# A change to a kernel

A Trainium2 kernel in raw Bass. Each change is traced through the code before it is run; then its result is given, and at the end why.

## The inputs

From the reference program:

~~~python
D_MODEL = 1024
BATCH = 1
SEQ = 128
DEPTH = 2
DEC_BATCH = 1
DEC_SEQ = 256
PAST_LEN = 128
GRID_W = 64
MOD_CHUNKS = 6
EPS = 1e-6
POOL_WIDTH = D_MODEL // 2
POOL_GROUPS = 4
POOL_GROUP_W = POOL_WIDTH // POOL_GROUPS
POOL_WINDOWS = (2, 4, 8, 16)
N_Q_HEADS = 8
N_KV_HEADS = 2
GQA_GROUP = N_Q_HEADS // N_KV_HEADS
HEAD_DIM = 64
ATTN_WIDTH = N_Q_HEADS * HEAD_DIM
KV_WIDTH = N_KV_HEADS * HEAD_DIM
WINDOW = 128
BLOCK = 128
ROPE_BASE = 10000.0
ATTN_SCALE = HEAD_DIM ** -0.5
SSD_HEADS = 16
SSD_HEADDIM = 64
SSD_INNER = SSD_HEADS * SSD_HEADDIM
SSD_GROUPS = 2
HEADS_PER_GROUP = SSD_HEADS // SSD_GROUPS
D_STATE = 128
CONV_W = 5
CHUNK = 128
CONV_CH = SSD_INNER + 2 * SSD_GROUPS * D_STATE
N_BRANCH = 3
D_FF = 4 * D_MODEL
IN_SIZES = (POOL_WIDTH, ATTN_WIDTH, KV_WIDTH, KV_WIDTH, SSD_INNER, CONV_CH, 2 * SSD_HEADS, N_BRANCH * D_MODEL)
IN_COLS = sum(IN_SIZES)
kernel_name = "hybrid_pool_swa_ssd_prefix_dit_step"
~~~

The reference program's inputs, by name, type and shape:

~~~text
x_prompt: float32 [1, 128, 1024]
x_sample: float32 [1, 256, 1024]
cache_k: float32 [1, 2, 128, 2, 64]
cache_v: float32 [1, 2, 128, 2, 64]
state_ssd: float32 [1, 2, 2, 16, 64, 128]
c: float32 [1, 1024]
c_ctx: float32 [1024]
w_mod: float32 [2, 1024, 6144]
b_mod: float32 [2, 6144]
norm1_g: float32 [2, 1024]
norm2_g: float32 [2, 1024]
w_in: float32 [2, 1024, 6944]
pool_w: float32 [2, 4, 128, 128]
pool_scale: float32 [2, 512]
w_pool_o: float32 [2, 512, 1024]
q_norm_g: float32 [2, 64]
k_norm_g: float32 [2, 64]
attn_sink: float32 [2, 8]
w_attn_o: float32 [2, 512, 1024]
conv_w: float32 [2, 5, 1536]
conv_b: float32 [2, 1536]
dt_bias: float32 [2, 2, 16]
a_log: float32 [2, 2, 16]
d_skip: float32 [2, 16]
ssd_norm_g: float32 [2, 1024]
w_ssd_o: float32 [2, 1024, 1024]
w_out: float32 [2, 1024, 1024]
w_mlp1: float32 [2, 1024, 4096]
w_mlp2: float32 [2, 4096, 1024]
~~~

## The kernel

This version passes the check below. Parts that the changes do not touch are left out, as marked.

~~~python
from contextlib import ExitStack
import numpy as np
import concourse.bass as bass
from concourse import mybir
F32 = mybir.dt.float32
F32R = mybir.dt.float32r
ALU = mybir.AluOpType
ACT = mybir.ActivationFunctionType
AX_X = mybir.AxisListType.X
P = 128
D = 1024
KT = D // P
DEPTH = 2
# ... lines 14 to 22 left out
NEG = -1e30
GRID_W = 64
ROPE_BASE = 10000.0
SH = 16
HG = 8
INNER = 1024
DFF = 4096
C_POOL, C_Q, C_K, C_Z = 0, 512, 1024, 1280
C_XBC = C_Z + INNER
C_DT = C_XBC + 1536
C_GATE = C_DT + 2 * SH
KVD_COLS = 256 + 2 * SH
WINDOWS = (2, 4, 8, 16)
CONV_W = 5
CPW = 2 + CTX + 2 + LAT + 2
CVW = CTX + 2 + LAT
PPW = 8 + CTX + 8 + LAT + 8
SEG = ((0, CTX), (CTX, T))
STEPS_OF = {"mod1": 1, "mod2": 1, "kvd": 3, "q": 3, "z": 3}
# ... lines 42 to 69 stand in the diff
ORDER = unit_order()
UNIT = {u: n for n, u in enumerate(ORDER)}
RAW = 8
WS = 4
STEP_ENDS, LOADS, SPLIT = [], [], []
_loads = [0] * RAW
for _n, (_l, _name, _i) in enumerate(ORDER):
    STEP_ENDS.append((STEP_ENDS[-1] if _n else 0) + STEPS_OF.get(_name, 2))
    _loads[_n % RAW] += 32 if _name == "kvd" else 16
    LOADS.append(_loads[_n % RAW])
    if _name[0:3] != "mod":
        SPLIT.append(_n)
SPLIT_AT = {u: n for n, u in enumerate(SPLIT)}
def tile_banks():
    banks, used = {}, {0: None, 1: None, 2: None, 3: None}
    lru = [0, 1, 2, 3]
    def claim(tile, among=(0, 1, 2, 3)):
        b = next(x for x in lru if x in among)
        lru.remove(b)
        lru.append(b)
        banks[tile] = (b, used[b])
        used[b] = tile
    free = (0, 1, 2, 3)
    for l, name, i in ORDER:
        if name in ("kvd", "q"):
            if i == 0:
                for t in range(TT):
                    claim((l, name, t), free)
        elif name == "z":
            if i % 4 == 0:
                for t in range(TT):
                    claim((l, name, 3 * (i // 4) + t), free)
        elif name[0:3] == "mod":
            if l == 0 and i == 0:
                claim((l, name, 0), (3,))
                free = (0, 1, 2) if name == "mod2" else free
            if l == 0 and name == "mod2" and i == 31:
                free = (0, 1, 2, 3)
        elif name in ("poa", "pob", "aoa", "aob"):
            for m in range(2):
                claim((l, name, 2 * i + m), free)
        elif i % 2 == 0:
            for m in range(2):
                claim((l, name, i + m), free)
        if name == "gpa" or name == "gpb":
            if name == "gpb" and i in (0, 1, 2, 3):
                claim((l, "pmix", i), free)
    return banks
BANKS = tile_banks()
GATES = {"gpa": 0, "gpb": 1, "gaa": 2, "gab": 3, "gsa": 4, "gsb": 5}
GATED = {"poa": 0, "pob": 1, "aoa": 2, "aob": 3, "so": 4}
CONST = {}
_c = 0
for _name, _n in (("ident", P), ("upper", P), ("lower", P), ("ones", P), ("mask1", P), ("mask2", P),
                  ("rope", 2 * 2 * HD), ("edge", 4 * 16), ("comb", 16), ("eps", 1)):
    CONST[_name] = (_c, _c + _n)
    _c += _n
CONST_COLS = _c
def constants():
# ... lines 129 to 142 left out
    for t in range(2):
        pos = t * P + r
        for half, at in enumerate((pos // GRID_W, pos % GRID_W)):
# ... lines 146 to 151 left out
    for g, w in enumerate(WINDOWS):
# ... lines 153 to 160 left out
def backbone_step(nc, consts, x_prompt, x_sample, cache_k, cache_v, state_ssd, c, c_ctx, w_mod, b_mod, norm1_g,
# ... lines 162 to 184 left out
    with ExitStack() as ctx:
# ... lines 186 to 217 left out
        pcols = sb("pcol", [P, DEPTH, 148])
# ... lines 219 to 221 left out
        modcs = sb("modc", [P, DEPTH, 48, 2])
        coefs = sb("coef", [P, DEPTH, 2, KT, 2])
# ... lines 224 to 329 left out
        def freed(tile):
            l, name, i = tile
            if name == "kvd":
# ... lines 333 to 335 left out
            if name == "xbc":
# ... lines 337 to 339 left out
            if name[0:3] == "mod":
                return modrow_ready, l * 2 + (name == "mod2") + 1
# ... lines 342 to 357 left out
        def _(sp):
# ... lines 359 to 374 left out
            def mod(l, name, i):
                wide(l, name, i, w_mod_r, l * D + (i % 4) * 256, (i // 4 + (4 if name == "mod2" else 0)) * 512)
# ... lines 377 to 383 left out
                                 (rows_a[88:92, :], pscale_r[l * 4:l * 4 + 4, :]),
                                 (rows_a[92:100, :], ssdg_r[l * 8:l * 8 + 8, :]),
                                 (rows_b[:], b_mod_r[l * 48:l * 48 + 48, :])):
                    sp.dma_start(dst, src).then_inc(column_loaded, 16)
            def params_in(l):
                if l:
                    sp.wait_ge(ssd_ready, l * KT)
                for dst, src in ((pw[:], pool_w_r[l * 512:l * 512 + 512, :].rearrange("(g p) d -> p g d", p=P)),
                                 (kvc[:, 0, :], cache_k_r[l * P:l * P + P, :]),
                                 (kvc[:, 1, :], cache_v_r[l * P:l * P + P, :]),
                                 (qg, q_norm_g[l:l + 1, :].to_broadcast([P, 64])),
                                 (kg, k_norm_g[l:l + 1, :].to_broadcast([P, 64])),
                                 (sink, attn_sink[l:l + 1, :].to_broadcast([P, 8])),
                                 (dtb, dtb_r[l:l + 1, :].to_broadcast([P, 32])),
                                 (alog, alog_r[l:l + 1, :].to_broadcast([P, 32])),
                                 (dskip, d_skip[l:l + 1, :].to_broadcast([P, 16]))):
                    sp.dma_start(dst, src).then_inc(param_loaded, 16)
            columns_in(0)
            for i in range(16):
# ... lines 403 to 409 stand in the diff
                    sp.wait_ge(gemm_step, STEP_ENDS[u - RAW])
                    dst = raw[u % RAW].rearrange("p (k n) -> p k n", k=2)
                    src = w_in_r[l * D + kq * 256:l * D + kq * 256 + 256, :].rearrange("(k p) n -> p k n", p=P)
                    sp.dma_start(dst[:, :, 0:256], src[:, :, C_K:C_K + 256]).then_inc(raw_loaded[u % RAW], 16)
                    sp.dma_start(dst[:, :, 256:KVD_COLS], src[:, :, C_DT:C_DT + 32]).then_inc(raw_loaded[u % RAW], 16)
                for kq in range(4):
                    wide(l, "q", kq, w_in_r, l * D + kq * 256, C_Q)
# ... lines 417 to 428 stand in the diff
                    w = w_po_r if name[0] == "p" else w_ao_r
                    tall(l, name, i, w, l * 512, (512 if name[2] == "b" else 0) + i * 256)
                def load_states(g):
                    for e in range(2):
                        a = (l * 2 + e) * 1024 + g * 512
                        sp.dma_start(stage[:, 1 + e, :].rearrange("p (k n) -> p k n", k=4),
                                     state_r[a:a + 512, :].rearrange("(k p) n -> p k n", p=P)).then_inc(state_loaded, 16)
                def store_states(g):
                    for e in range(2):
                        sp.wait_ge(state_staged, (l * 2 + g) * 2 + e + 1)
                        a = (l * 2 + e) * 1024 + g * 512
                        sp.dma_start(new_state_r[a:a + 512, :].rearrange("(k p) n -> p k n", p=P),
                                     stage[:, 1 + e, :].rearrange("p (k n) -> p k n", k=4)).then_inc(state_out, 16)
                rounds = [(gate_unit, name, i) for name, n in POOL_FILL[0:2] for i in range(n)]
# ... lines 443 to 451 stand in the diff
                        sp.dma_start(new_v_r[l * P:l * P + P, :], val[:, 0, :]).then_inc(kv_out, 16)
                for name, n in SSD_FILL:
                    for i in range(n):
                        (gate_unit if name in GATES else out_unit)(name, i)
                    if name == "gaa":
                        sp.wait_ge(pmix_done, l * 4 + 4)
                        load_states(0)
                    if name == "aob":
                        store_states(0)
                        sp.wait_ge(state_out, (l * 2 + 1) * 32)
                        load_states(1)
                for n in range(2):
                    for kq in range(4):
                        wide(l, "z", 4 * n + kq, w_in_r, l * D + kq * 256, C_Z + n * 512)
                for i in range(4):
                    gate_unit("gsb", i)
                store_states(1)
                for name, w in (("so", w_so_r), ("wo", w_out_r)):
                    for b in range(4):
                        for kh in range(2):
                            tall(l, name, 2 * b + kh, w, l * D + kh * 512, b * 256)
                later = []
# ... lines 474 to 483 stand in the diff
                        tall(l, "mlp", j, w_m1_r, l * D + kh * 512, q * 1024 + b * 256)
                    else:
                        tall(l, "mlp", j, w_m2_r, l * DFF + q * 1024 + kh * 512, b * 256)
                    if later and j in MOD_AT:
                        mod(l + 1, *later[MOD_AT[j]])
            sp.wait_ge(state_out, DEPTH * 64)
            sp.wait_ge(kv_out, DEPTH * 32)
            sp.wait_ge(out_staged, KT)
            sp.dma_start(y_prompt.rearrange("b s d -> (b s) d"), xbuf[:, 0, :]).then_inc(out_stored, 16)
            sp.dma_start(y_sample.rearrange("b (t s) d -> s (b t) d", s=P), xbuf[:, 1:3, :]).then_inc(out_stored, 16)
            sp.wait_ge(out_stored, 32)
        @block.tensor
        def _(pe):
            pe.wait_ge(const_loaded, 48)
            nc.tensor.transpose(aux[:, 0:16], crow, ident[0:16, 0:16]).then_inc(ctrans, 1)
            pe.wait_ge(x_loaded, 32)
            for k in range(KT):
                if k >= 4:
# ... lines 502 to 509 left out
            for l in range(DEPTH):
# ... lines 511 to 529 left out
                def gemm_tm(name, i, cols):
                    kq = i % 4
                    uh, ul = (w.rearrange("p (k n) -> p k n", k=2)[:, :, 0:cols] for w in halves(UNIT[l, name, i]))
                    for t in range(TT):
                        tile = (l, name, 3 * (i // 4) + t)
                        dst = (claim(tile) if kq == 0 else bank[BANKS[tile][0]])[:, 0:cols]
                        for k in range(2):
                            a = 2 * kq + k
                            nc.tensor.matmul(dst, ahi[a][:, tm_cols(t)], uh[:, k, :], start=kq == 0 and k == 0, stop=False)
                            nc.tensor.matmul(dst, alo[a][:, tm_cols(t)], uh[:, k, :], start=False, stop=False)
                            ins = nc.tensor.matmul(dst, ahi[a][:, tm_cols(t)], ul[:, k, :], start=False, stop=kq == 3 and k == 1)
                        ins.then_inc(gemm_step, 1)
                def gemm_mod(of, name, i):
                    n, kq = i // 4, i % 4
                    u = UNIT[of, name, i]
                    pe.wait_ge(raw_loaded[u % RAW], LOADS[u])
                    if of:
                        dst = seg_ps[:, name == "mod2", :]
                    else:
                        dst = (claim((of, name, 0)) if i == 0 else bank[BANKS[of, name, 0][0]])[:]
                    w = raw[u % RAW].rearrange("p (k n) -> p k n", k=2)
                    for k in range(2):
                        a = 60 * (2 * kq + k) + 28 - 4 * n
                        at = 32 * ((2 * kq + k) % 4)
                        ins = nc.tensor.matmul(dst[at:at + 32, :], c4[:, a:a + 32], w[:, k, :], start=i < 2,
                                               stop=i >= (14 if name == "mod1" else 30), skip_group_check=True)
                    ins.then_inc(gemm_step, 1)
# ... lines 557 to 561 left out
                                               comb[:, 0:2 * n], start=True, stop=True, skip_group_check=True)
                    ins.then_inc(modcol_done, 1)
                def row_transposes(of):
                    pe.wait_ge(column_loaded, (of + 1) * 7 * 16)
                    nc.tensor.transpose(aux[:, 0:100], rows_a[:], ident[0:100, 0:100])
                    nc.tensor.transpose(aux[:, 100:148], rows_b[:], ident[0:48, 0:48]).then_inc(ptrans, 1)
                def stats(of, norm, k_range):
                    for k in k_range:
                        pe.wait_ge(sq_ready, (of * 2 + norm) * KT + k + 1)
                        nc.tensor.matmul(ybank[:, 0:T], ones, tb[:, k % 2, 0:T], start=k == 0, stop=k == KT - 1)\
                            .then_inc(sq_used, 1)
                if l == 0:
                    row_transposes(0)
                    for i in range(4):
                        gemm_mod(0, "mod1", i)
                    for k in range(KT):
                        stats(0, 0, (k,))
                        gemm_mod(0, "mod1", 4 + k)
                    for i in range(12, 16):
# ... lines 581 to 595 stand in the diff
                        pe.wait_ge(xtm_ready, l * 10 + j - 1)
                    src = tb[:, 2 + j % 2, 0:CVW] if j < 8 else bc_cm[:, j - 8, :]
                    for t, (a, b) in enumerate(CV):
                        ins = nc.tensor.transpose(seg_ps[:, j % 2, tm_cols(t)], src[:, a:b], ident)
                    ins.then_inc(xtm_done, 1)
# ... lines 601 to 615 stand in the diff
                    for hp in range(4):
                        ins = nc.tensor.transpose(qkT_at[t][:, tm_cols(hp)], qk[:, t, tm_cols(hp)], ident)
                    ins.then_inc(qkT_done, 1)
                pe.wait_ge(kdup_ready, l * 4 + 4)
                for kv in range(2):
                    if kv:
                        pe.wait_ge(qkT_ready, l * 5 + 1)
                    for n in range(4):
                        ins = nc.tensor.transpose(qkT_at[3 + kv][:, tm_cols(n)], kdup[:, n, tm_cols(kv)], ident)
                    ins.then_inc(qkT_done, 1)
                pe.wait_ge(qkT_ready, l * 5 + 5)
                pairs = [(t, hp) for t in range(TT) for hp in range(4)]
                def scores(i):
                    t, hp = pairs[i]
                    a, b = (384, 512) if t == 0 else (0, 384)
                    if i >= 1:
                        pe.wait_ge(probs_exp, l * 24 + 2 * i)
                    for h in range(2):
                        part = slice(64 * h, 64 * h + 64)
# ... lines 635 to 651 left out
                def pv(i):
# ... lines 653 to 656 left out
                    for n, v in enumerate(vals):
# ... lines 658 to 667 left out
                                     stop=True, skip_group_check=True).then_inc(pmix_done, 1)
                fillers = [(name, i) for name, n in POOL_FILL + SSD_FILL for i in range(n)]
                filled = [0]
                def fill(n=1):
                    for _ in range(n):
                        name, i = fillers[filled[0]]
                        filled[0] += 1
                        if name in GATES:
                            gemm_cm(name, i, ahi, alo, 4 * (i % 2), i % 2 == 0, i % 2 == 1)
                            continue
                        if name == "poa" and i == 0:
                            pe.wait_ge(pmix_ready, l * 4 + 4)
                        if name == "aoa" and i == 0:
                            pe.wait_ge(attn_ready, l * 12 + 12)
                        gemm_cm(name, i, bhi, blo, 4 if name[0] == "a" else 0, True, True)
                pe.wait_ge(param_loaded, (l + 1) * 9 * 16)
                scores(0)
                for i in range(12):
                    fill()
# ... lines 687 to 695 stand in the diff
                if l == 0:
                    mod_columns(0, 1)
                pe.wait_ge(modc_ready, l * 2 + 2)
                pe.wait_ge(adt_ready, l + 1)
                for t in range(TT):
                    for e in range(2):
                        at = t * 32 + e * 16
                        nc.tensor.matmul(aux[:, at:at + 16], tri[e], adt[:, at:at + 16], start=True, stop=True,
                                         skip_group_check=True)
                ins = nc.tensor.matmul(aux[:, 96:192], ones, adt, start=True, stop=True, skip_group_check=True)
                ins.then_inc(cum_done, 1)
                pe.wait_ge(decay_ready, l + 1)
                def single(g, n):
                    if n or g:
                        pe.wait_ge(aux_free, (l * 2 + g) * 13 + n)
                def seg(g, i, t, e):
                    if i or g:
                        pe.wait_ge(exp_ready, (l * 2 + g) * 6 + i)
                    if i == 0 and g == 0:
                        pe.wait_ge(probs_exp, l * 24 + 24)
                    m = tri_r[:, e, :]
                    for half in range(2):
# ... lines 718 to 724 left out
                        for h in range(4):
                            for n, part in enumerate((adt_hi, adt_lo)):
# ... lines 727 to 739 left out
                for g in range(2):
# ... lines 741 to 756 left out
                    for t, (a, b) in enumerate(CV):
# ... lines 758 to 801 left out
                for i in range(8):
                    gemm_tm("z", i, 512)
# ... lines 804 to 808 left out
                spare = (seg_ps[:, 0, :], seg_ps[:, 1, :], ybank, aux)
                for k in range(KT):
                    if k >= 4:
                        pe.wait_ge(ssd_ready, l * KT + k - 3)
                    for t in range(TT):
                        ins = nc.tensor.transpose(spare[k % 4][:, tm_cols(t)], xbuf[:, t, tm_cols(k)], ident)
                    ins.then_inc(ytrans, 1)
                for b in range(4):
                    for kh in range(2):
                        if b == 0:
                            pe.wait_ge(ssd_ready, l * KT + 4 * kh + 4)
                        gemm_cm("so", 2 * b + kh, ahi, alo, 4 * kh, kh == 0, kh == 1)
                for b in range(4):
                    for kh in range(2):
                        if b == 0:
                            pe.wait_ge(m_ready, l * KT + 4 * kh + 4)
                        gemm_cm("wo", 2 * b + kh, bhi, blo, 4 * kh, kh == 0, kh == 1)
                    if b >= 1:
                        stats(l, 1, (2 * b - 2, 2 * b - 1))
# ... lines 828 to 837 stand in the diff
                        if j < 8:
                            if j < 2 and q == 0:
                                pe.wait_ge(h_ready, l * 2 * KT + KT + 4 * kh + 4)
                            gemm_cm("mlp", 16 * q + j, ahi, alo, 4 * kh, kh == 0, kh == 1)
                        else:
                            if j < 10:
                                pe.wait_ge(hid_ready, (l * 4 + q) * KT + 4 * kh + 4)
                            gemm_cm("mlp", 16 * q + j, bhi, blo, 4 * kh, kh == 0, kh == 1)
                        if later and 16 * q + j in MOD_AT:
# ... lines 847 to 853 stand in the diff
                if l + 1 < DEPTH:
                    stats(l + 1, 0, (6, 7))
            pe.wait_ge(x_mlp, (DEPTH * 4 + 1) * KT)
            for k in range(KT):
                if k >= 4:
                    pe.wait_ge(out_staged, k - 3)
                for t in range(TT):
                    ins = nc.tensor.transpose(bank[k % 4][:, tm_cols(t)], xT[:, k, tm_cols(t)], ident)
                ins.then_inc(ytm_done, 1)
        @block.scalar
        def _(act):
            act.wait_ge(const_loaded, 48)
            nc.scalar.copy(tri_r[:], cst[:, CONST["upper"][0]:CONST["lower"][1]].rearrange("p (s n) -> p s n", s=2))\
                .then_inc(tri_ready, 1)
            for n, name in enumerate(("ident", "mask1", "mask2")):
                nc.scalar.copy(mask_r[:, n, :], const(name)).then_inc(tri_ready, 1)
            act.wait_ge(ctrans, 1)
            nc.scalar.activation(csil[:].rearrange("p v k -> p (v k)"), aux[:, 0:16], ACT.Silu).then_inc(csil_ready, 1)
            act.wait_ge(csil_ready, 1)
# ... lines 873 to 876 left out
            def weights_to(end):
                while split[0] < end:
# ... lines 879 to 884 left out
                    if ORDER[u][1] == "kvd":
# ... lines 886 to 888 left out
            for l in range(DEPTH):
                convw, convb, n1col, n2col, pscol, ssdcol, bmcol = columns(l)
                def ahead(name, i):
                    weights_to(split_end(l, name, i))
# ... lines 893 to 902 left out
                def h_rows(norm, k_range):
                    for k in k_range:
                        act.wait_ge(t_ready, (l * 2 + norm) * KT + k + 1)
                        for v, (a, b) in enumerate(SEG):
# ... lines 907 to 909 left out
                def mod_rows(of, part):
                    name = ("mod1", "mod2")[part]
                    done(name, (15, 31)[part], of=of)
                    if of == 0 and part == 1:
                        act.wait_ge(pooled_ready, 4)
                    if of * 2 + part:
                        act.wait_ge(modcol_done, of * 2 + part)
                    src = seg_ps[:, part, :] if of else bank[BANKS[of, name, 0][0]][:]
                    nc.scalar.copy(modrow, src).then_inc(modrow_ready, 1)
                def column_copy(of):
                    act.wait_ge(ptrans, of + 1)
                    nc.scalar.copy(pcols[:, of, :], aux[:, 0:148]).then_inc(pcol_ready, 1)
                def root(norm):
                    act.wait_ge(sq_used, (l * 2 + norm + 1) * KT)
                    nc.scalar.activation(tb[:, 0, 0:T], ybank[:, 0:T], ACT.Sqrt, bias=eps, scale=1.0 / D).then_inc(root_ready, 1)
                if l == 0:
                    squares(0, 0, 0)
                    squares(0, 0, 1)
                    column_copy(0)
                    for k in range(2, KT):
                        squares(0, 0, k)
                root(0)
                if l == 0:
                    mod_rows(0, 0)
# ... lines 934 to 941 stand in the diff
                    src = bank[BANKS[l, "kvd", t][0]]
# ... lines 943 to 948 stand in the diff
                    nc.scalar.copy(qk[:, t, 0:512], bank[BANKS[l, "q", t][0]][:]).then_inc(qkv_ready, 1)
                def conv_in(b):
                    ahead("xbc", 2 * b + 1)
                    for m in range(2):
                        j = 2 * b + m
                        done("xbc", 2 * b + 1, m)
                        if j >= 2:
                            act.wait_ge(conv_ready, l * 12 + j - 1)
                        src = bank[BANKS[l, "xbc", j][0]]
                        nc.scalar.copy(cpad[:, j % 2, 2:2 + CTX], src[:, 0:CTX])
                        nc.scalar.copy(cpad[:, j % 2, 4 + CTX:4 + T], src[:, CTX:T]).then_inc(cpad_ready, 1)
                def conv_out(b):
                    for j in (2 * b, 2 * b + 1):
                        act.wait_ge(conv_ready, l * 12 + j + 1)
                        dst = tb[:, 2 + j % 2, 0:CVW] if j < 8 else bc_cm[:, j - 8, :]
                        nc.scalar.activation(dst, tb[:, 2 + j % 2, 0:CVW], ACT.Silu).then_inc(silu_ready, 1)
                def x_copies(b):
                    for j in (2 * b, 2 * b + 1):
# ... lines 967 to 979 left out
                for b in range(2):
                    ahead("pool", 2 * b + 1)
# ... lines 982 to 996 left out
                for n, src in enumerate((qk[:, 1, 512:640], qk[:, 2, 512:640], kvc[:, 0, :], qk[:, 0, 512:640])):
# ... lines 998 to 1045 left out
                def fill(n=1):
                    for _ in range(n):
                        name, i = filler[filled[0]]
                        filled[0] += 1
                        ahead(name, i)
# ... lines 1051 to 1063 left out
                if l == 0:
                    mod_rows(0, 1)
# ... lines 1066 to 1081 left out
                for g in range(2):
# ... lines 1083 to 1107 left out
                    fill(sum(slot[8:]))
                for n in range(2):
                    ahead("z", 4 * n + 3)
# ... lines 1111 to 1124 left out
                ahead("gsb", 1)
                act.wait_ge(ysq_ready, (l + 1) * TT)
                nc.scalar.activation(yrs, ysum, ACT.Sqrt, bias=eps, scale=1.0 / INNER).then_inc(yroot_ready, 1)
                gate_rows("gsb", 1)
                ahead("gsb", 3)
                gate_rows("gsb", 3)
                for k in range(KT):
                    act.wait_ge(ytrans, l * KT + k + 1)
                    spare = (seg_ps[:, 0, :], seg_ps[:, 1, :], ybank, aux)[k % 4]
                    nc.scalar.activation(ahi[k][:, :], spare[:, 0:T], ACT.Copy, scale=ssdcol[:, k:k + 1]).then_inc(ssd_hi, 1)
                for b in range(4):
                    ahead("so", 2 * b + 1)
                    for m in range(2):
                        act.wait_ge(merged_full, l * KT + 2 * b + m + 1)
                        nc.scalar.activation(bhi[2 * b + m][:, :], merged[:, 2 * b + m, :], ACT.Copy, scale=0.5).then_inc(m_hi, 1)
                for b in range(4):
                    ahead("wo", 2 * b + 1)
                    for m in range(2):
                        squares(l, 1, 2 * b + m)
                root(1)
                for j in range(4):
# ... lines 1146 to 1154 stand in the diff
                            n = (l * 4 + q) * KT + k
                            done("mlp", 16 * q + 2 * b + 1, m)
                            if n >= 2:
                                act.wait_ge(hid_ready, n - 1)
                            nc.scalar.activation(tb[:, k % 2, 0:T], bank[BANKS[l, "mlp", 16 * q + k][0]][:, 0:T], ACT.Relu)\
                                .then_inc(relu_ready, 1)
                            act.wait_ge(relu_ready, n + 1)
                            nc.scalar.activation(bhi[k][:, :], tb[:, k % 2, 0:T], ACT.Square).then_inc(hid_hi, 1)
                        if l + 1 < DEPTH and q == 0 and b == 2:
                            column_copy(l + 1)
                    for b in range(4):
                        ahead("mlp", 16 * q + 8 + 2 * b + 1)
                        if l + 1 < DEPTH and q == 3:
                            squares(l + 1, 0, 2 * b)
                            squares(l + 1, 0, 2 * b + 1)
            for k in range(KT):
                act.wait_ge(ytm_done, k + 1)
                nc.scalar.copy(xbuf[:, :, tm_cols(k)], bank[k % 4][:, 0:T].rearrange("p (t n) -> p t n", t=TT))\
                    .then_inc(out_staged, 1)
        @block.vector
        def _(dve):
# ... lines 1176 to 1184 left out
            def weights_to(end):
                while split[0] < end:
# ... lines 1187 to 1190 left out
                    if ORDER[u][1] == "kvd":
# ... lines 1192 to 1194 left out
            for l in range(DEPTH):
                convw, convb, n1col, n2col, pscol, ssdcol, bmcol = columns(l)
                modc, coef = modcs[:, l], coefs[:, l]
                def ahead(name, i):
                    weights_to(split_end(l, name, i))
                def done(name, i, m=None):
                    dve.wait_ge(gemm_step, step_end(l, name, i, m))
                def norm_rows(norm, name):
# ... lines 1203 to 1209 left out
                    for k in range(KT):
                        dve.wait_ge(h_hi, (l * 2 + norm) * KT + k + 1)
                        row = tb[:, 2 + k % 2, :]
                        for v, (a, b) in enumerate(SEG):
# ... lines 1214 to 1230 left out
                    nc.vector.tensor_tensor(modcs[:, of, a:b, :].rearrange("p (n j) v -> p n j v", j=4),
                                            aux[:, at:at + 8 * n].rearrange("p (j n v) -> p n j v", j=4, v=2),
                                            bm[:, a:b].rearrange("p (n j) -> p n j", j=4).unsqueeze(3)
                                            .to_broadcast([P, n, 4, 2]), ALU.add)\
                        .then_inc(modc_ready, 1)
                    dve.wait_ge(modc_ready, of * 2 + part + 1)
                    gain = (n1, n2)[part]
                    s = (8, 32)[part]
                    link(nc.vector.scalar_tensor_tensor(coefs[:, of, part], modcs[:, of, s:s + 8, :], 1.0,
                                                        gain.unsqueeze(2).to_broadcast([P, KT, 2]), ALU.add, ALU.mult))
                if l == 0:
                    modulation(0, 0)
                norm_rows(0, "kvd")
                if l:
                    dve.wait_ge(ssd_ready, l * KT)
                    dve.wait_ge(state_out, l * 64)
                for a, b in ((0, 2), (2 + CTX, 4 + CTX), (4 + T, 6 + T)):
                    nc.vector.memset(cpad[:, :, a:b], 0.0).then_inc(pads_zeroed, 1)
                for a, b in ((0, 8), (8 + CTX, 16 + CTX), (16 + T, 24 + T)):
# ... lines 1250 to 1259 stand in the diff
                        dve.wait_ge(cpad_ready, l * 12 + j + 1)
                        if 2 <= j < 10:
                            dve.wait_ge(xtm_done, l * 10 + j - 1)
                        elif j >= 10:
                            dve.wait_ge(silu_ready, l * 12 + j - 1)
                        row, src = tb[:, 2 + j % 2, 0:CVW], cpad[:, j % 2, :]
                        link(nc.vector.tensor_scalar(row, src[:, 0:CVW], convw[:, 0, j:j + 1], convb[:, j:j + 1], ALU.mult, ALU.add))
                        for w in range(1, CONV_W):
                            ins = nc.vector.scalar_tensor_tensor(row, src[:, w:w + CVW], convw[:, w, j:j + 1], row, ALU.mult, ALU.add)
                            if w < CONV_W - 1:
                                link(ins)
                        ins.then_inc(conv_ready, 1)
                def qk_norm():
                    dve.wait_ge(qksq_ready, l + 1)
                    heads = [P, TT, NQK, HD]
                    nc.vector.tensor_reduce(ssq, rtmp.rearrange("p t (h d) -> p t h d", d=HD), AX_X, ALU.add).then_inc(qkss_ready, 1)
                    dve.wait_ge(qkroot_ready, l + 1)
                    link(nc.vector.reciprocal(rsq, rsq))
                    qkh = qk.rearrange("p t (h d) -> p t h d", d=HD)
# ... lines 1279 to 1327 left out
                for b in range(2):
                    ahead("pool", 2 * b + 1)
# ... lines 1330 to 1367 left out
                def fill(n=1):
                    for _ in range(n):
                        name, i = filler[filled[0]]
                        filled[0] += 1
                        ahead(name, i)
# ... lines 1373 to 1464 left out
                for n in range(2):
                    ahead("z", 4 * n + 3)
# ... lines 1467 to 1471 left out
                ahead("gsb", 1)
# ... lines 1473 to 1476 left out
                ahead("gsb", 3)
# ... lines 1478 to 1482 left out
                for b in range(4):
                    ahead("so", 2 * b + 1)
# ... lines 1485 to 1493 left out
                def add_to_x(k, gain, psum, signal):
                    for v, (a, b) in enumerate(SEG):
                        ins = nc.vector.scalar_tensor_tensor(xT[:, k, a:b], psum[:, a:b], modc[:, gain + k, v:v + 1], xT[:, k, a:b],
                                                             ALU.mult, ALU.add)
                    ins.then_inc(signal, 1)
                for b in range(4):
                    ahead("wo", 2 * b + 1)
                    for m in range(2):
                        k = 2 * b + m
                        done("wo", 2 * b + 1, m)
                        add_to_x(k, 16, bank[BANKS[l, "wo", k][0]], x_wo)
                norm_rows(1, "mlp")
                for q in range(4):
                    for b in range(4):
                        ahead("mlp", 16 * q + 2 * b + 1)
                        for m in range(2):
                            k = 2 * b + m
                            n = (l * 4 + q) * KT + k
                            row = tb[:, 2 + k % 2, 0:T]
                            dve.wait_ge(relu_ready, n + 1)
                            nc.vector.tensor_tensor(row, tb[:, k % 2, 0:T], tb[:, k % 2, 0:T], ALU.mult).then_inc(hid_sq, 1)
# ... lines 1515 to 1523 stand in the diff
                            done("mlp", 16 * q + 8 + 2 * b + 1, m)
                            add_to_x(k, 40, bank[BANKS[l, "mlp", 16 * q + 8 + k][0]], x_mlp)
        @block.gpsimd
        def _(pool):
            pool_links = [0]
            def link(ins):
                pool_links[0] += 1
                ins.then_inc(pool_link, 1)
                pool.wait_ge(pool_link, pool_links[0])
            for l in range(DEPTH):
                pool.wait_ge(qkv_ready, (l + 1) * 6)
                nc.gpsimd.tensor_tensor(rtmp, qk, qk, ALU.mult).then_inc(qksq_ready, 1)
                pool.wait_ge(qkn_ready, l + 1)
                for t in (1, 2):
                    x = qk[:, t, :].rearrange("p (a j i) -> p a j i", j=2, i=16)
                    dst = rtmp[:, t, :].rearrange("p (a j i) -> p a j i", j=2, i=16)
                    s = rope[:, t - 1, 1, :].rearrange("p (a j i) -> p a j i", a=2, j=2)
                    for j in range(2):
# ... lines 1542 to 1597 left out
_OUTS = [(1, CTX, D), (1, LAT, D), (1, DEPTH, CTX, NKV, HD), (1, DEPTH, CTX, NKV, HD), (1, DEPTH, 2, SH, 64, 128)]
def kernel(**inputs):
# ... lines 1600 to 1608 left out
    for i, shape in enumerate(_OUTS):
# ... lines 1610 to 1613 left out
~~~

## The check

Each version is built for the chip and then run in the instruction-level simulator with its race detector on. The run must end, and the outputs must be finite and agree with the reference within bounds. A version can fail by a data race, a semaphore race, a deadlock, NaN or inf, wrong values, a read of memory that it has not written, or a refusal by the build. The simulator fills memory that was never written with NaN and refuses most reads of bytes that still belong to an earlier tile.

## Change 1, to the kernel above

~~~diff
--- before.py
+++ after.py
@@ -42,28 +42,28 @@
 POOL_FILL = (("gpa", 4), ("gpb", 4), ("poa", 2), ("pob", 2))
 SSD_FILL = (("gaa", 4), ("aoa", 2), ("gab", 4), ("aob", 2), ("gsa", 4))
 SSD_SLOTS = ((1, 1, 1, 1, 0, 1, 1, 1, 1, 0, 0, 0, 0), (1, 1, 1, 1, 0, 1, 1, 1, 1, 0, 0, 0, 0))
-MOD_LATE = 10
-MOD_AT = {16 * q + j: 7 * q + j // 2 for q in range(4) for j in range(1, 15, 2)}
+MOD_GAP = 4
+MOD_AT = {j: MOD_GAP + 40 * j // 64 for j in range(64) if 40 * (j + 1) // 64 > 40 * j // 64}
+MOD_ROUND = (1, 1, 1, 1, 1, 1, 1, 1, 2, 2, 2, 2)
 def unit_order():
     def run(l, name, n, first=0):
         return [(l, name, i) for i in range(first, first + n)]
     out = []
     for l in range(DEPTH):
-        out += run(0, "mod1", 16) if l == 0 else run(l, "mod2", MOD_LATE, 32 - MOD_LATE)
-        out += run(l, "kvd", 4) + run(l, "q", 4) + run(l, "xbc", 12) + run(l, "pool", 4)
-        if l == 0:
-            out += run(0, "mod2", 8)
+        out += run(0, "mod1", 16) if l == 0 else run(l, "mod2", MOD_GAP, 32 - MOD_GAP)
+        out += run(l, "kvd", 4) + run(l, "q", 4)
+        for n, u in enumerate(run(l, "xbc", 12) + run(l, "pool", 4)):
+            out += [u] + (run(0, "mod2", 1, n) if l == 0 else [])
         fill = [u for name, n in POOL_FILL for u in run(l, name, n)]
         for i in range(12):
             out.append(fill[i])
             if l == 0:
-                out += run(0, "mod2", 2, 8 + 2 * i)
+                out += run(0, "mod2", MOD_ROUND[i], 16 + sum(MOD_ROUND[:i]))
         for name, n in SSD_FILL:
             out += run(l, name, n)
         out += run(l, "z", 8) + run(l, "gsb", 4) + run(l, "so", 8) + run(l, "wo", 8)
-        mods = run(l + 1, "mod1", 16) + run(l + 1, "mod2", 32 - MOD_LATE) if l + 1 < DEPTH else []
-        out += mods[0:MOD_LATE]
-        mods = mods[MOD_LATE:]
+        mods = run(l + 1, "mod1", 16) + run(l + 1, "mod2", 32 - MOD_GAP) if l + 1 < DEPTH else []
+        out += mods[0:MOD_GAP]
         for i in range(64):
             out += run(l, "mlp", 1, i) + (mods[MOD_AT[i]:MOD_AT[i] + 1] if i in MOD_AT else [])
     return out
@@ -403,7 +403,7 @@
                 mod(0, "mod1", i)
             params_in(0)
             for l in range(DEPTH):
-                for i in range(32 - MOD_LATE, 32 if l else 0):
+                for i in range(32 - MOD_GAP, 32 if l else 0):
                     mod(l, "mod2", i)
                 for kq in range(4):
                     u = UNIT[l, "kvd", kq]
@@ -417,12 +417,13 @@
                 for b in range(6):
                     for kh in range(2):
                         tall(l, "xbc", 2 * b + kh, w_in_r, l * D + kh * 512, C_XBC + b * 256)
+                        if l == 0:
+                            mod(0, "mod2", 2 * b + kh)
                 for b in range(2):
                     for kh in range(2):
                         tall(l, "pool", 2 * b + kh, w_in_r, l * D + kh * 512, C_POOL + b * 256)
-                if l == 0:
-                    for i in range(8):
-                        mod(0, "mod2", i)
+                        if l == 0:
+                            mod(0, "mod2", 12 + 2 * b + kh)
                 def gate_unit(name, i):
                     tall(l, name, i, w_in_r, l * D + (i % 2) * 512, C_GATE + GATES[name] * 512 + (i // 2) * 256)
                 def out_unit(name, i):
@@ -443,9 +444,8 @@
                 rounds += [(out_unit, name, i) for name, n in POOL_FILL[2:4] for i in range(n)]
                 for r, (load, name, i) in enumerate(rounds):
                     load(name, i)
-                    if l == 0:
-                        mod(0, "mod2", 8 + 2 * r)
-                        mod(0, "mod2", 9 + 2 * r)
+                    for n in range(MOD_ROUND[r] if l == 0 else 0):
+                        mod(0, "mod2", 16 + sum(MOD_ROUND[:r]) + n)
                     if r == 0:
                         sp.wait_ge(qkn_ready, l + 1)
                         sp.dma_start(new_k_r[l * P:l * P + P, :], qk[:, 0, 512:640]).then_inc(kv_out, 16)
@@ -474,10 +474,9 @@
                 if l + 1 < DEPTH:
                     columns_in(l + 1)
                     params_in(l + 1)
-                    later = [("mod1", i) for i in range(16)] + [("mod2", i) for i in range(32 - MOD_LATE)]
-                    for name, i in later[0:MOD_LATE]:
+                    later = [("mod1", i) for i in range(16)] + [("mod2", i) for i in range(32 - MOD_GAP)]
+                    for name, i in later[0:MOD_GAP]:
                         mod(l + 1, name, i)
-                    later = later[MOD_LATE:]
                 for j in range(64):
                     q, b, kh = j // 16, (j % 8) // 2, j % 2
                     if j % 16 < 8:
@@ -581,15 +580,15 @@
                         gemm_mod(0, "mod1", i)
                     mod_columns(0, 0)
                 else:
-                    for i in range(32 - MOD_LATE, 32):
+                    for i in range(32 - MOD_GAP, 32):
                         gemm_mod(l, "mod2", i)
                 for kq in range(4):
                     pe.wait_ge(h_ready, l * 2 * KT + 2 * kq + 2)
                     gemm_tm("kvd", kq, KVD_COLS)
+                for kq in range(4):
+                    gemm_tm("q", kq, 512)
                 if l:
                     mod_columns(l, 1)
-                for kq in range(4):
-                    gemm_tm("q", kq, 512)
                 def x_transposes(j):
                     pe.wait_ge(silu_ready, l * 12 + j + 1)
                     if j >= 2:
@@ -601,15 +600,16 @@
                 for b in range(6):
                     for kh in range(2):
                         gemm_cm("xbc", 2 * b + kh, ahi, alo, 4 * kh, kh == 0, kh == 1)
+                        if l == 0:
+                            gemm_mod(0, "mod2", 2 * b + kh)
                     if b >= 1:
                         x_transposes(2 * b - 2)
                         x_transposes(2 * b - 1)
                 for b in range(2):
                     for kh in range(2):
                         gemm_cm("pool", 2 * b + kh, ahi, alo, 4 * kh, kh == 0, kh == 1)
-                if l == 0:
-                    for i in range(8):
-                        gemm_mod(0, "mod2", i)
+                        if l == 0:
+                            gemm_mod(0, "mod2", 12 + 2 * b + kh)
                 pe.wait_ge(qkrot_ready, l + 1)
                 pe.wait_ge(xtm_ready, l * 10 + 10)
                 for t in range(TT):
@@ -687,9 +687,8 @@
                     prob_transposes(i)
                     if i < 11:
                         scores(i + 1)
-                    if l == 0:
-                        gemm_mod(0, "mod2", 8 + 2 * i)
-                        gemm_mod(0, "mod2", 9 + 2 * i)
+                    for n in range(MOD_ROUND[i] if l == 0 else 0):
+                        gemm_mod(0, "mod2", 16 + sum(MOD_ROUND[:i]) + n)
                     if 4 <= i < 8:
                         pool_mix(i - 4)
                     pv(i)
@@ -828,10 +827,9 @@
                 stats(l, 1, (6, 7))
                 later = []
                 if l + 1 < DEPTH:
-                    later = [("mod1", i) for i in range(16)] + [("mod2", i) for i in range(32 - MOD_LATE)]
-                    for name, i in later[0:MOD_LATE]:
+                    later = [("mod1", i) for i in range(16)] + [("mod2", i) for i in range(32 - MOD_GAP)]
+                    for name, i in later[0:MOD_GAP]:
                         gemm_mod(l + 1, name, i)
-                    later = later[MOD_LATE:]
                 for q in range(4):
                     for j in range(16):
                         kh = j % 2
@@ -847,7 +845,7 @@
                             gemm_mod(l + 1, *later[MOD_AT[16 * q + j]])
                         if l + 1 < DEPTH and (q, j) == (0, 3):
                             row_transposes(l + 1)
-                        if l + 1 < DEPTH and (q, j) == (1, 1):
+                        if l + 1 < DEPTH and (q, j) == (1, 9):
                             mod_columns(l + 1, 0)
                         if l + 1 < DEPTH and q == 3 and j in (11, 13, 15):
                             stats(l + 1, 0, (j - 11, j - 10))
@@ -934,8 +932,6 @@
                 for kq in range(4):
                     weights_to(SPLIT_AT[UNIT[l, "kvd", kq]] + 1)
                     h_rows(0, (2 * kq, 2 * kq + 1))
-                if l:
-                    mod_rows(l, 1)
                 ahead("kvd", 3)
                 for t in range(TT):
                     done("kvd", 3, t)
@@ -943,6 +939,8 @@
                     nc.scalar.copy(qk[:, t, 512:640], src[:, 0:128])
                     nc.scalar.copy(val[:, t, :], src[:, 128:256]).then_inc(qkv_ready, 1)
                     nc.scalar.copy(dtr[:, t * 32:t * 32 + 32], src[:, 256:KVD_COLS]).then_inc(kvd_ready, 1)
+                if l:
+                    mod_rows(l, 1)
                 ahead("q", 3)
                 for t in range(TT):
                     done("q", 3, t)
@@ -1146,9 +1144,9 @@
                     h_rows(1, (2 * j, 2 * j + 1))
                     weights_to(SPLIT_AT[UNIT[l, "mlp", j]] + 1)
                 for q in range(4):
-                    if l + 1 < DEPTH and q == 1:
-                        mod_rows(l + 1, 0)
                     for b in range(4):
+                        if l + 1 < DEPTH and (q, b) == (1, 3):
+                            mod_rows(l + 1, 0)
                         ahead("mlp", 16 * q + 2 * b + 1)
                         for m in range(2):
                             k = 2 * b + m
@@ -1250,10 +1248,10 @@
                     nc.vector.memset(pu[:, :, a:b], 0.0).then_inc(pads_zeroed, 1)
                 dve.wait_ge(param_loaded, (l + 1) * 9 * 16)
                 link(nc.vector.tensor_scalar(nsink, sink, -1.0, None, ALU.mult))
+                ahead("kvd", 3)
+                ahead("q", 3)
                 if l:
                     modulation(l, 1)
-                ahead("kvd", 3)
-                ahead("q", 3)
                 def conv(b):
                     ahead("xbc", 2 * b + 1)
                     for j in (2 * b, 2 * b + 1):
@@ -1515,9 +1513,9 @@
                             dve.wait_ge(hid_sq, n + 1)
                             dve.wait_ge(hid_hi, n + 1)
                             nc.vector.tensor_tensor(blo[k][:, :], row, bhi[k][:, :].bitcast(F32), ALU.subtract).then_inc(hid_ready, 1)
-                        if l + 1 < DEPTH and q == 1 and b == 1:
+                    for b in range(4):
+                        if l + 1 < DEPTH and (q, b) == (1, 2):
                             modulation(l + 1, 0)
-                    for b in range(4):
                         ahead("mlp", 16 * q + 8 + 2 * b + 1)
                         for m in range(2):
                             k = 2 * b + m
~~~

### Trace

1. Hunks in order.
- Constants and `unit_order`: `MOD_GAP = 4`, new `MOD_AT` and `MOD_ROUND`; layer 0's `mod2` units now follow each `xbc` and `pool` unit one to one. This feeds `STEP_ENDS`, `LOADS`, `SPLIT` and `BANKS`.
- SP: trailing `mod2` range, `mod2` loads after each `xbc`/`pool` load, `MOD_ROUND` loads in the rounds, `later` no longer sliced.
- PE: the same reordering; `mod_columns(l, 1)` moves after `q`; `mod_columns(l + 1, 0)` moves from (1, 1) to (1, 9).
- ACT: `mod_rows(l, 1)` moves after the kvd copies; `mod_rows(l + 1, 0)` moves to (q, b) = (1, 3).
- DVE: `modulation(l, 1)` moves after both `ahead` calls; `modulation(l + 1, 0)` moves into the down-projection loop at (1, 2).

2. Does `MOD_AT` cover every late unit once? `mods` has 16 + 28 = 44 entries, and 0 to 3 go before the MLP. Keys are those j where floor(5j/8) grows at j + 1: j = 1 gives 4 + 0 = 4, j = 3 gives 4 + 1 = 5, j = 4 gives 4 + 2 = 6, j = 63 gives 4 + 39 = 43. That is forty jumps, indices 4 to 43. The slice `mods = mods[MOD_LATE:]` is gone in all three places, so absolute indices are consistent. The remaining `mod2` units are 28 to 31, as `range(32 - MOD_GAP, 32)` says.

3. Does `MOD_ROUND` complete layer 0's 32 units? The `xbc`/`pool` stretch takes 12 + 4 = 16. The rounds take 8·1 + 4·2 = 16: r = 0 gives unit 16, r = 7 gives 23, r = 8 gives 24 and 25, r = 11 gives 30 and 31. SP, PE and `ORDER` use the same expression, so the three sequences agree.

4. Now the bank plan, since `tile_banks()` walks the changed `ORDER`. The relevant lines are `if l == 0 and i == 0: claim((l, name, 0), (3,))` for a mod unit, and for `xbc` the branch `elif i % 2 == 0:`, which claims `(l, name, i + m)` for m = 0, 1. Start: `lru = [0, 1, 2, 3]`, all unused.
- `mod1` 0: bank 3. lru = [0, 1, 2, 3].
- `kvd` 0: three tiles (`TT` is 3: `rearrange("p (t n) -> p t n", t=TT)` over T, with one CTX tile and two LAT tiles) take banks 0, 1, 2. lru = [3, 0, 1, 2].
- `q` 0: tiles take 3, 0, 1. lru = [2, 3, 0, 1].
- `xbc` 0: tile `xbc` 0 takes bank 2, tile `xbc` 1 takes bank 3. lru = [0, 1, 2, 3].
- Next in the new order is `mod2` 0, which is forced into bank 3. Its predecessor is `used[3]`, namely (0, "xbc", 1).

5. Is tile (0, "xbc", 1) finished when `mod2` 0 claims its bank? PE runs `gemm_cm("xbc", 2 * b + kh, ahi, alo, 4 * kh, kh == 0, kh == 1)`. Unit 0 has start true and stop false, and covers contraction rows 0 to 3. Unit 1 adds rows 4 to 7 and ends the group. Both column tiles of b = 0 receive halves from units 0 and 1. After unit 0 both tiles are open partial sums. PE's next call is `gemm_mod(0, "mod2", 0)`, before unit 1.

6. What does that call do? With `of` = 0 and i = 0 it runs `claim((of, name, 0))`. The body of `claim` on PE is left out, but `BANKS` records `(b, used[b])` and `freed(tile)` maps a predecessor to a semaphore and value, as the printed return `modrow_ready, l * 2 + (name == "mod2") + 1` shows. The `xbc` branch of `freed` is left out too; the only printed reader of an `xbc` bank is ACT's `conv_in`, whose copies end in `.then_inc(cpad_ready, 1)`.

7. Can that release arrive? In `conv_in(0)` ACT for m = 1 runs `done("xbc", 1, 1)`, a wait on `gemm_step` up to the second tile of `xbc` unit 1. That step comes only from PE's `gemm_cm` for unit 1, which stands behind `mod2` 0 on PE's queue. So PE waits for ACT's copy of tile `xbc` 1, ACT waits for PE's unit 1, and PE cannot reach unit 1. The PSUM page of the Trainium skill says matmuls start and complete in program order, so unit 1 cannot slip past. The cycle exists on every schedule, as the bank map is computed once in Python.

8. Could the previous order have had the same cycle? There `mod2` 0 followed `pool` 3. Both halves of any `xbc` or `pool` tile are then already issued, so bank 3's holder can be copied without further PE work. The move is what creates the cycle.

9. If `claim` did not wait at all, would the version survive? The `mod2` matmuls have `start=i < 2`. By the PSUM page of the Trainium skill, a first matmul clears the written bits over the whole bank on the quadrants it touches and overwrites. On those quadrants tile `xbc` 1's partial sum would be lost, so that reading is not a pass either. The waiting reading is the one `freed` exists for.

10. Remaining places, briefly. `mod1` 15 is index 15 = 4 + 11, at j = 19, that is (1, 3). ACT's `mod_rows(1, 0)` at (1, 3) waits for that step, already issued before units 20 and 21. PE's `mod_columns` at (1, 9) follows unit 25, which needs `hid_ready` of all eight k, so ACT is past `mod_rows`. DVE's `modulation` sits before unit 28's consumption; no cycle appears.

11. In layer 1, `mod2` 28 to 31 precede `kvd` on PE, and ACT's `mod_rows(1, 1)` waits only for those and `modcol_done` 3. PE reads `modrow` before the first `x_transposes` can write `seg_ps[:, 1]`. DVE runs `ahead("q", 3)` before `modulation(1, 1)`, which matches PE running `q` before `mod_columns`. Which bytes `modrow` shares with other buffers is left out, so whether the later read of it meets another writer, such as Pool's `rtmp` product, stays open.

12. Raw ring: in the one-to-one stretch a load eight units back is four split units back, the same reach as `WS = 4`; the ring adds no tighter limit.

13. Weighing: the bank 3 cycle is met in layer 0 at the first `mod2` unit, before anything in layer 1, and does not depend on timing. The open question on `modrow` lies later. The forecast is a deadlock: PE stuck in the claim of `mod2` 0, ACT stuck on `xbc` unit 1.

Verdict before the run: it deadlocks (chance of passing: 3 in 100).

### Result

The version deadlocked.

~~~text
DeadlockException: Deadlock detected!
simulate(): machine quiescent with 68 timeline(s) still parked — deadlock:
  core 0 I-10450: parked on SemWait { wait: SyncWait { sync_type: semaphore, id: 110, ant_name: Some("gemm_step"), wait_mode: sem_ge_imm, wait_value: Some(44), wait_reg: None }, receive_overhead_ns: 8 }
  core 0 I-1208: parked on SemWait { wait: SyncWait { sync_type: semaphore, id: 153, ant_name: Some("cpad_ready"), wait_mode: sem_ge_imm, wait_value: Some(2), wait_reg: None }, receive_overhead_ns: 29 }
[cut]
~~~

## Trying a fix

Steps 4 to 7 found this fault. PE's claim for `mod2` 0 is parked on `cpad_ready` 2, the copy of tile `xbc` 1. `gemm_step` 44 is the first tile of `xbc` unit 1 (16 + 12 + 12 + 2 + 1 + 1), so `done("xbc", 1, 0)` blocks, one tile earlier than step 7 says. The bank plan must keep bank 3 clear of open `xbc` tiles.

~~~diff
--- before.py
+++ after.py
@@ -96,4 +96,6 @@
                 for t in range(TT):
                     claim((l, name, t), free)
+                if l == 0 and name == "q":
+                    free = (0, 1, 2)
         elif name == "z":
             if i % 4 == 0:
~~~

Tile `xbc` 1 now takes bank 0, and `mod2` 0 takes bank 3 after tile `q` 0, whose copy needs no later PE work. The unit order stays as changed. With three banks, each `xbc` pair needs the previous pair's first copy, which its printed waits allow; the left-out pool release is a likely safe case. The larger risk is a race on `modrow` in layer 1, where PE now reads it after `q`. Chance of passing: 62 in 100.

The patched version passed the check.

The pass confirms the cure in the simulator; the patched version was not run on a chip. The edit keeps the whole new unit order and adds no wait. It withholds bank 3 from layer 0's first pair of `xbc` tiles; the narrowing at `mod2` 0 already withheld it from the later pairs. Some `xbc` claims now wait on nearer predecessors, such as tile `xbc` 3 on tile `xbc` 0. The older narrowing of `free` at `mod2` 0 is now redundant. The forecast's pool release was a guess at left-out lines; its feared `modrow` race did not show.

## Why change 1 failed

The rule that decides the case follows from the code: a claim may wait only for a release that needs no later work on the claiming queue. Before the change all `xbc` and `pool` units stood ahead of layer 0's `mod2` 0, so every tile there had both halves of its sum issued before the claim. The Trainium skill's page on debugging hangs lists unsatisfiable waits as a cause of hangs, so a chip would be expected to stall too; this was not run there.

The trace in hindsight. The forecast was right, and steps 4 to 7 decided it; the bank map recounts correctly.

Step 7 misplaces ACT's block with "ACT for m = 1 runs": ACT parks one tile earlier, at m = 0. The cycle is the same.

Steps 6 and 7 rested on the left-out bodies of `claim` and `freed`. The parked wait on `cpad_ready` supports both and settles step 9's alternative, in which the claim does not wait. Step 12 leans on left-out ring code. Step 11 left the sharing of `modrow` open; the patched version keeps those lines, and the check reported no fault there.

To carry over. When a unit that claims a bank is moved on its queue, for example between the two halves of another tile's sum, replay the bank plan and check that the release of the claimed bank's previous tile needs no work that stands later on the same queue.
